# A change to a kernel

A Trainium2 kernel in raw Bass. Each change is traced through the code before it is run; then its result is given, and at the end why.

## The inputs

From the reference program:

~~~python
D_MODEL = 1024
BATCH = 1
SEQ = 128
DEPTH = 2
DEC_BATCH = 1
DEC_SEQ = 128
PAST_LEN = 128
GRID_W = 64
N_EVEN = (DEPTH + 1) // 2
N_ODD = DEPTH // 2
EPS = 1e-6
SSD_HEADS = 16
SSD_HEAD_DIM = 64
D_SSD = SSD_HEADS * SSD_HEAD_DIM
SSD_GROUPS = 2
SSD_STATE = 128
SSD_CONV = 5
SSD_CHUNK = 128
CONV_DIM = D_SSD + 2 * SSD_GROUPS * SSD_STATE
ATT_HEADS = 16
ATT_KV_HEADS = 4
ATT_REP = ATT_HEADS // ATT_KV_HEADS
ATT_HEAD_DIM = 64
D_ATT = ATT_HEADS * ATT_HEAD_DIM
ATT_KV_DIM = ATT_KV_HEADS * ATT_HEAD_DIM
WINDOW = 128
ATT_BLOCK = 128
ATT_SCALE = ATT_HEAD_DIM ** -0.5
ROPE_BASE = 10000.0
GLA_HEADS = 4
GLA_DK = D_MODEL // 2
GLA_DV = D_MODEL
GLA_HEAD_K = GLA_DK // GLA_HEADS
GLA_HEAD_V = GLA_DV // GLA_HEADS
GLA_LOWRANK = 16
GLA_GATE_NORM = 16.0
GLA_CHUNK = 64
N_EXPERT_GROUPS = 4
EXPERTS_PER_GROUP = 4
N_EXPERTS = N_EXPERT_GROUPS * EXPERTS_PER_GROUP
TOP_K = 2
D_EXPERT = 512
D_IN_EVEN = D_SSD + CONV_DIM + 2 * SSD_HEADS + D_ATT + 2 * ATT_KV_DIM
~~~

The reference program's inputs, by name, type and shape:

~~~text
x_prompt: float32 [1, 128, 1024]
x_sample: float32 [1, 128, 1024]
cache_k_attn: float32 [1, 1, 128, 4, 64]
cache_v_attn: float32 [1, 1, 128, 4, 64]
state_ssd_fwd: float32 [1, 1, 16, 64, 128]
state_ssd_bwd: float32 [1, 1, 16, 64, 128]
state_gla_fwd: float32 [1, 1, 4, 128, 256]
state_gla_bwd: float32 [1, 1, 4, 128, 256]
c: float32 [1, 1024]
c_ctx: float32 [1024]
w_ada: float32 [2, 1024, 6144]
b_ada: float32 [2, 6144]
norm_mix_w: float32 [2, 1024]
norm_ffn_w: float32 [2, 1024]
w_in_even: float32 [1, 1024, 4128]
conv_w: float32 [1, 5, 1536]
conv_b: float32 [1, 1536]
dt_bias_fwd: float32 [1, 16]
dt_bias_bwd: float32 [1, 16]
a_log_fwd: float32 [1, 16]
a_log_bwd: float32 [1, 16]
d_skip: float32 [1, 16]
ssd_norm_w: float32 [1, 1024]
attn_sink: float32 [1, 16]
w_out_even: float32 [1, 2048, 1024]
w_in_odd: float32 [1, 1024, 3104]
w_gk2_fwd: float32 [1, 16, 512]
b_gk_fwd: float32 [1, 512]
w_gk2_bwd: float32 [1, 16, 512]
b_gk_bwd: float32 [1, 512]
gla_norm_w: float32 [1, 256]
w_out_odd: float32 [1, 1024, 1024]
w_router_group: float32 [2, 1024, 4]
b_router_group: float32 [2, 4]
w_router_expert: float32 [2, 1024, 16]
b_router_expert: float32 [2, 16]
w_gate_exp: float32 [2, 16, 1024, 512]
w_up_exp: float32 [2, 16, 1024, 512]
w_down_exp: float32 [2, 16, 512, 1024]
final_norm_w: float32 [1024]
~~~

## The kernel

This version passes the check below. Parts that the changes do not touch are left out, as marked.

~~~python
from contextlib import ExitStack
import numpy as np
import concourse.bass as bass
from concourse import mybir
F32 = mybir.dt.float32
ACT = mybir.ActivationFunctionType
ALU = mybir.AluOpType
AX = mybir.AxisListType
P = 128
D = 1024
KT = D // P
T = 256
NS = 2
GRID_W = 64
EPS = 1e-6
HEADS, HP, NST = 16, 64, 128
CONV_TILES = 12
TAPS = 5
KVH = 4
SCALE = 0.125
LOWRANK = 16
GH, GK, GV, CH = 4, 128, 256, 64
GLA_SCALE = float(GK) ** -0.5
NE, FE = 16, 512
FT = FE // P
CHUNK = 2048
RING = 6
PER_EXPERT = 6
PAIRS = NE // 2
CAP = 64
PAIR_ORDER = [(a, c) for a in range(2) for c in range(4)] + [(a, c) for a in range(2) for c in (4, 5)]
assert 2 * PER_EXPERT % RING == 0 and RING >= PER_EXPERT
COMBOS = ((0, 0, 0), (0, 0, 1), (0, 1, 1), (0, 1, 0), (1, 0, 0), (1, 1, 1))
BADA, NMIX, NFFN = 0, 96, 112
CONVW, CONVB, SSDN, GLAN, FINN, CVEC, CCTX = 128, 188, 200, 208, 210, 218, 226
(IDENT, ONES, MEAN_D, MEAN_V, LE, GE, GT, LT, BLE, BGE, BGT, BLT, COS, SIN, ROT, IOTA) = range(16)
NCONST = 17
FAR = 1024.0
def constants():
    i = np.arange(P)
    k, m = i[:, None], i[None, :]
    c = np.zeros((NCONST, P, P), np.float32)
    same = (k // CH) == (m // CH)
    c[IDENT] = k == m
    c[ONES] = 1.0
    c[MEAN_D] = 1.0 / D
    c[MEAN_V] = 1.0 / GV
    c[LE], c[GE], c[GT], c[LT] = k <= m, k >= m, k > m, k < m
    for n, cond in ((BLE, k <= m), (BGE, k >= m), (BGT, k > m), (BLT, k < m)):
        c[n] = (cond & same) / 16.0
    c[IOTA], c[IOTA + 1] = m - FAR, m + P - FAR
    quarter = 16
    inv = (np.float32(10000.0) ** (-np.arange(quarter, dtype=np.float32) / np.float32(quarter))).astype(np.float32)
    d = i % 64
    pos = np.where(d[:, None] < 32, m // GRID_W, m % GRID_W).astype(np.float32)
    ang = (pos * inv[d % quarter][:, None]).astype(np.float32)
    c[COS], c[SIN] = np.cos(ang), np.sin(ang)
    for q in range(P):
        if q % 32 < quarter:
            c[ROT][q + quarter, q] = -1.0
        else:
            c[ROT][q - quarter, q] = 1.0
    return np.ascontiguousarray(c.transpose(1, 0, 2))
DTX, DTA, DTT, DTE, DTU, DTL, DT, TE, WS = 0, 64, 128, 192, 256, 320, 384, 448, 480
CBM = 512
MX, NEGM, RSUM, SNKD, SNKE, RINV = 0, 16, 32, 48, 64, 80
(LG, GMAX, OHG, GEX, EPR, EL, EMX, OH1, P2, M2, OH2, DEN, GPR, LOC, CMB, VAL, VMX, SEL, RK, CNT) = \
    (0, 40, 48, 56, 64, 96, 104, 120, 128, 136, 144, 152, 156, 160, 192, 224, 232, 256, 288, 320)
def build(nc, A, O):
    with ExitStack() as ctx:
        def sb(name, shape):
            return ctx.enter_context(nc.sbuf_tensor(name, shape, F32))
        sems = {}
        def S(name):
            if name not in sems:
                sems[name] = ctx.enter_context(nc.semaphore(name))
            return sems[name]
        ring = sb("ring", [P, RING, CHUNK])
        cst = sb("cst", [P, NCONST, P])
        xT = sb("xT", [P, KT, T])
        hT = sb("hT", [P, KT, T])
        rows = sb("rows", [P, 2, P])
        feat = sb("feat", [P, 2 * P])
        csilu = sb("csilu", [P, KT, NS])
        mods = sb("mods", [P, 2, 48, NS])
        rstd = sb("rstd", [P, GH, T])
        xpad = sb("xpad", [P, CONV_TILES, NS, P + TAPS - 1])
        xbc = sb("xbc", [P, CONV_TILES, T])
        zs = sb("zs", [P, KT, T])
        yatt = sb("yatt", [P, KT, T])
        qT = sb("qT", [P, KT, T])
        kv = sb("kv", [P, NS, 512])
        xtok = sb("xtok", [P, NS, D])
        btok = sb("btok", [P, 2 * P])
        wide = sb("wide", [P, 6, 2048])
        wdt = sb("wdt", [P, KT, 32])
        wlr = sb("wlr", [P, KT, 32])
        wr = sb("wr", [P, 2, KT, 20])
        br = sb("br", [P, 2, 20])
        dtb = sb("dtb", [P, 32])
        alog = sb("alog", [P, 32])
        dskb = sb("dskb", [P, HEADS])
        dsk = sb("dsk", [P, KT])
        sink = sb("sink", [P, HEADS])
        ckv = sb("ckv", [P, 2, 256])
        wg = sb("wg", [LOWRANK + 1, 2, 512])
        lr = sb("lr", [LOWRANK + 1, 2 * T])
        tiny = sb("tiny", [P, 1024])
        need = ctx.enter_context(nc.sbuf_tensor("need", [P, 2], mybir.dt.int32))
        pref = sb("pref", [P, 4])
        eps = sb("eps", [P, 1])
        ps = ctx.enter_context(nc.psum_tensor("ps", [P, 8, 512], F32))
        zero = rows[:, :, :].rearrange("p a b -> p (a b)")
        def C(n):
            return cst[:, n, :]
        def W(i):
            return wide[:, i, :]
# ... lines 118 to 121 left out
        U = xpf[:, 0:2048]
        KTC, KTL, KTP = xpf[:, 0:512], xpf[:, 512:1024], xpf[:, 1024:1536]
        QR, KR = xpf[:, 1536:2560], xpf[:, 2560:3072]
        ATT = xpf[:, 0:1024].rearrange("p (s h t) -> p s h t", s=NS, h=GH)
        ATB = xpf[:, 1024:2048].rearrange("p (s h t) -> p s h t", s=NS, h=GH)
        CT = W(0).rearrange("p (i t) -> p i t", i=PAIRS)
        DISP, DISW = W(2), W(3)
        HG = W(1)[:, 0:1024].rearrange("p (k c) -> p k c", k=KT)
        YS = W(1)[:, 1024:2048]
        HACT = W(4)[:, 0:512].rearrange("p (a f c) -> p a f c", a=2, f=FT)
        SIL = W(4)[:, 512:1024].rearrange("p (a f c) -> p a f c", a=2, f=FT)
        YT = W(5)[:, 0:1024].rearrange("p (m a c) -> p m a c", m=KT, a=2)
        O_HG = W(4)[:, 1024:1536].rearrange("p (k c) -> p k c", k=KT)
        O_ACT, O_SIL = (W(4)[:, c:c + 256].rearrange("p (f c) -> p f c", f=FT) for c in (1536, 1792))
        O_YT = W(5)[:, 1024:1536].rearrange("p (m c) -> p m c", m=KT)
        O_CT = W(5)[0:CAP, 1536:1792]
        O_DISP, O_DISW = W(5)[:, 1792:1920], W(5)[:, 1920:2048]
        O_YS = W(1)[0:CAP, 0:1024]
        def tk(s):
            return slice(s * P, (s + 1) * P)
        def heads(ap, n=HEADS):
            return ap.rearrange("p (h w) -> p h w", h=n)
        w_in = (A["w_in_even"][0], A["w_in_odd"][0])
        w_out = (A["w_out_even"][0], A["w_out_odd"][0])
        IN = ([1024 + 256 * i for i in range(6)] + [3616, 3872] + [2592 + 256 * i for i in range(4)]
# ... lines 147 to 150 left out
        pos, at = {}, 0
        for name, n in (("ada0", n_ada), ("in0", len(IN[0])), ("out0", n_out[0]), ("moe0", NE * PER_EXPERT),
                        ("ada1", n_ada), ("in1", len(IN[1])), ("out1", n_out[1]), ("moe1", NE * PER_EXPERT)):
            pos[name] = at
            at += n
        def slot(n, k):
            return ring[:, n % RING, :].rearrange("p (k n) -> p k n", k=k)
        def wait_landed(pe, n, rounds=0):
            pe.wait_ge(S(f"landed{n % RING}"), rounds * 16 + 16 * (n // RING + 1))
        def stepper(eng, name):
            count = [0]
            def step(ins):
                count[0] += 1
                ins.then_inc(S(name), 1)
                eng.wait_ge(S(name), count[0])
            return step
        def place(i, n):
            return (i % 2) * (n // 2) + i // 2
        def mm(pe, out, lhsT, rhs, first, last, shared=False):
            return pe.matmul(out, lhsT, rhs, start=first, stop=last, skip_group_check=shared)
        block = ctx.enter_context(nc.Block())
        @block.sync
        def _(sp):
            def load(n, src, k, rounds=0):
                sp.dma_start(slot(n, k), src).then_inc(S(f"landed{n % RING}"), 16)
            def wait_free(n, rounds=0):
                sp.wait_ge(S("slot_used"), rounds * RING + (n + 1 - RING))
            def ada(l, c, rounds):
                src = A["w_ada"][l].rearrange("(k p) n -> p k n", p=P)
                return src[:, :, bass.ds(rounds * (RING * 256) + c * 256, 256)]
            for l in range(2):
                base = pos[f"ada{l}"]
                for c in range(RING):
                    if base + c >= RING:
                        wait_free(base + c)
                    load(base + c, ada(l, c, 0), KT)
                with sp.Fori(1, n_ada // RING) as i:
                    for c in range(RING):
                        wait_free(base + c, i)
                        load(base + c, ada(l, c, i), KT)
                for j, c0 in enumerate(IN[l]):
                    wait_free(pos[f"in{l}"] + j)
                    load(pos[f"in{l}"] + j, w_in[l][:, c0:c0 + 256].rearrange("(k p) n -> p k n", p=P), KT)
                for j in range(n_out[l]):
                    wait_free(pos[f"out{l}"] + j)
                    load(pos[f"out{l}"] + j, w_out[l][256 * j:256 * j + 256, :].rearrange("(k p) n -> p k n", p=P), 2)
                base = pos[f"moe{l}"]
                wgu = [A[w][l].rearrange("e (k p) f -> p e k f", p=P) for w in ("w_gate_exp", "w_up_exp")]
                wd = A["w_down_exp"][l].rearrange("e (j k p) d -> p e j k d", p=P, k=2)
                def expert(e, c, n):
                    if c < 4:
                        src = wgu[c // 2][:, bass.ds(e, 1), :, (c % 2) * 256:(c % 2 + 1) * 256]
                        return slot(n, KT), src.rearrange("p a k f -> p (a k) f")
                    src = wd[:, bass.ds(e, 1), c - 4, :, :]
                    return slot(n, 2), src.rearrange("p a k d -> p (a k) d")
                with sp.Fori(0, PAIRS) as i:
                    for n, (a, c) in enumerate(PAIR_ORDER):
                        wait_free(base + n, i * (2 * PER_EXPERT // RING))
                        dst, src = expert(i * 2 + a, c, base + n)
                        sp.dma_start(dst, src).then_inc(S(f"landed{(base + n) % RING}"), 16)
                sp.wait_ge(S("need"), l + 1)
                most = sp.value_load(need[0:1, l:l + 1], min_val=0, max_val=T)
                with sp.If(most > CAP):
                    sp.wait_ge(S("slot_used"), base + NE * PER_EXPERT)
                    with sp.Fori(0, NE) as e:
                        with sp.Fori(1, T // CAP) as r:
                            it = e * (T // CAP - 1) + r
                            for c in range(PER_EXPERT):
                                sp.wait_ge(S(f"o{l}_used"), it * PER_EXPERT + (c + 1 - PER_EXPERT))
                                dst, src = expert(e, c, c)
                                sp.dma_start(dst, src).then_inc(S(f"o{l}_landed{c}"), 16)
            for s in range(NS):
                sp.wait_ge(S("y_tok"), 2 * s + 2)
                sp.dma_start(O[s][0], xtok[:, s, :]).then_inc(S("y_stored"), 16)
            sp.wait_ge(S("y_stored"), 32)
        O_STEPS = 6
        SMALL = 16 * (7 + 8 + 2 + 1 + 4)
        @block.gpsimd
        def _(pool):
            def load(dst, src):
                pool.dma_start(dst, src).then_inc(S("small_in"), 16)
            def spread(src, n):
                return src.rearrange("(a n) -> a n", a=1).broadcast_to([P, n])
            pool.memset(xpf, 0.0).then_inc(S("pad_zero"), 1)
            load(wdt[:, :, :], w_in[0][:, 2560:2592].rearrange("(k p) n -> p k n", p=P))
            load(dtb[:, 0:16], spread(A["dt_bias_fwd"][0], 16))
            load(dtb[:, 16:32], spread(A["dt_bias_bwd"][0], 16))
            load(alog[:, 0:16], spread(A["a_log_fwd"][0], 16))
            load(alog[:, 16:32], spread(A["a_log_bwd"][0], 16))
            load(dskb[:, :], spread(A["d_skip"][0], 16))
            load(sink[:, :], spread(A["attn_sink"][0], 16))
            for l in range(2):
                load(wr[:, l, :, 0:4], A["w_router_group"][l].rearrange("(k p) n -> p k n", p=P))
                load(wr[:, l, :, 4:20], A["w_router_expert"][l].rearrange("(k p) n -> p k n", p=P))
                load(br[:, l, 0:4], spread(A["b_router_group"][l], 4))
                load(br[:, l, 4:20], spread(A["b_router_expert"][l], 16))
            load(ckv[:, 0, :], A["cache_k_attn"][0, 0].rearrange("t h d -> t (h d)"))
            load(ckv[:, 1, :], A["cache_v_attn"][0, 0].rearrange("t h d -> t (h d)"))
            load(wlr[:, :, :], w_in[1][:, 3072:3104].rearrange("(k p) n -> p k n", p=P))
            load(wg[0:16, 0, :], A["w_gk2_fwd"][0])
            load(wg[0:16, 1, :], A["w_gk2_bwd"][0])
            load(wg[16:17, 0, :], A["b_gk_fwd"])
            load(wg[16:17, 1, :], A["b_gk_bwd"])
            pool.wait_ge(S("proj_free"), 8)
            pool.wait_ge(S("small_in"), SMALL)
            for n, keys in enumerate((kv[:, 0, 0:256], kv[:, 1, 0:256], ckv[:, 0, :])):
                pool.tensor_copy(W(5)[:, n * 512:(n + 1) * 512].rearrange("p (j a d) -> p j a d", j=KVH, a=2),
                                 keys.rearrange("p (j d) -> p j d", j=KVH)[:, :, None, :].broadcast_to([P, KVH, 2, 64])).then_inc(S("keys_twice"), 1)
            after = (0, 4, 8, 16)
            pool.wait_ge(S("dtA"), 1)
            pool.wait_ge(S("conv_done"), CONV_TILES)
            pool.wait_ge(S("consts_in"), 16)
            for n in range(4):
                if n:
                    pool.wait_ge(S("seg_raw"), after[n])
                a0 = DTA + 16 * n
                pool.tensor_tensor(heads(U), C(GE if n % 2 else LE)[:, None, :].broadcast_to([P, HEADS, P]),
                                   tiny[:, a0:a0 + 16][:, :, None].broadcast_to([P, HEADS, P]),
                                   ALU.mult).then_inc(S("U_ready"), 1)
        @block.tensor
        def _(pe):
            def used(ins):
                ins.then_inc(S("slot_used"), 1)
            def turn(out, in_, n=P):
                return pe.transpose(out, in_, cst[0:n, IDENT, 0:n])
            pe.wait_ge(S("consts_in"), 16)
            pe.wait_ge(S("rows_in"), 160)
            turn(ps[:, 0, 0:P], rows[:, 0, :])
            turn(ps[:, 0, P:P + 106], rows[0:106, 1, :], 106).then_inc(S("rows_turned"), 1)
# ... lines 280 to 284 left out
            def ada(l):
                if l == 0:
                    pe.wait_ge(S("csilu"), 2)
                with pe.Fori(0, n_ada // RING) as i:
                    for c in range(RING):
                        n = pos[f"ada{l}"] + c
                        wait_landed(pe, n, i)
                        for m in range(2):
                            for k in range(KT):
                                last = mm(pe, ps[:, 7, bass.ds(i * (4 * RING) + (4 * c + 2 * m), 2)],
                                          slot(n, KT)[:, k, m * P:(m + 1) * P], csilu[:, k, :], k == 0, k == KT - 1)
                        used(last)
            def norm(i):
                pe.wait_ge(S("sq"), i + 1)
                for k in range(KT):
                    last = mm(pe, ps[:, 0, 0:T], C(MEAN_D), hT[:, k, :], k == 0, k == KT - 1)
                last.then_inc(S("ss"), 1)
            def project(n, b, by_token):
                wait_landed(pe, n)
                for m in range(2):
                    for k in range(KT):
                        if by_token:
                            last = mm(pe, ps[:, b, m * T:(m + 1) * T], hT[:, k, tk(m)], slot(n, KT)[:, k, :], k == 0, k == KT - 1)
                        else:
                            last = mm(pe, ps[:, b, m * T:(m + 1) * T], slot(n, KT)[:, k, m * P:(m + 1) * P], hT[:, k, :], k == 0, k == KT - 1)
                used(last)
            def projections(l):
                done = 0 if l == 0 else len(IN[0])
                for j in range(len(IN[l])):
                    if done + j >= 4:
                        pe.wait_ge(S("proj_free"), done + j - 3)
                    project(pos[f"in{l}"] + j, 1 + j % 4, j in ((6, 7) if l == 0 else range(2, 8)))
            def out_project(l, src):
                for c in range(n_out[l]):
                    n = pos[f"out{l}"] + c
                    wait_landed(pe, n)
                    for k in range(2):
                        t = 2 * c + k
                        for m in range(KT):
                            last = mm(pe, ps[:, 4 + m // 2, (m % 2) * T:(m % 2 + 1) * T], slot(n, 2)[:, k, m * P:(m + 1) * P],
                                      src(t), t == 0 and m % 2 == 0, t == 2 * n_out[l] - 1, shared=True)
                    used(last)
# ... lines 327 to 519 left out
            def moe(l):
# ... lines 521 to 534 left out
                mm(pe, ps[:, 1, 32:48], C(ONES), sel[1], False, True).then_inc(S("rank_raw"), 1)
                for g in range(4):
                    if g == 1:
                        pe.wait_ge(S("rank_read"), l + 1)
                    for k in range(4):
                        last = turn(ps[:, g, k * P:(k + 1) * P], hT[:, (g % 2) * 4 + k, tk(g // 2)])
                    last.then_inc(S("htok_raw"), 1)
                pe.wait_ge(S("disp"), l + 1)
                for q in range(4):
                    pe.wait_ge(S("htok"), 4 * l + q + 1)
                    for i in range(4 * q, 4 * q + 4):
                        last = turn(ps[:, q, (i % 4) * P:(i % 4 + 1) * P], DISW[:, (i % 2) * D + (i // 2) * P:(i % 2) * D + (i // 2 + 1) * P])
                    last.then_inc(S("ct_raw"), 1)
                pe.wait_ge(S("ct"), 4 * l + 4)
                base = pos[f"moe{l}"]
                def gate_up(bank, x, n0, wait, mark, cap=CAP):
                    for c in range(4):
                        wait(n0 + c)
                        for m in range(2):
                            o = (c // 2) * FT * cap + (2 * (c % 2) + m) * cap
                            for k in range(KT):
                                last = mm(pe, ps[:, bank, o:o + cap], slot(n0 + c, KT)[:, k, m * P:(m + 1) * P], x[:, k, :], k == 0, k == KT - 1)
                        mark(last)
                def down(bank, x, n0, wait, mark, cap=CAP):
                    wait(n0)
                    wait(n0 + 1)
                    for m in range(KT):
                        for f in range(FT):
                            last = mm(pe, ps[:, bank, m * cap:(m + 1) * cap], slot(n0 + f // 2, 2)[:, f % 2, m * P:(m + 1) * P], x[:, f, :], f == 0, f == FT - 1)
                            if m == KT - 1 and f % 2:
                                mark(last)
                with pe.Fori(0, PAIRS) as i:
                    def wait(n):
                        wait_landed(pe, n, i * (2 * PER_EXPERT // RING))
                    done = i + (l * PAIRS)
                    for k in range(KT):
                        for s in range(NS):
                            last = mm(pe, ps[:, k // 4, (k % 4) * P:(k % 4 + 1) * P], xtok[:, s, k * P:(k + 1) * P],
                                      DISP[:, bass.ds(i * P + s * D, P)], s == 0, s == 1)
                    last.then_inc(S("gathered"), 1)
                    pe.wait_ge(S("hg"), done * 2 + 2)
                    for a in range(2):
                        gate_up(2 + a, HG[:, :, a * CAP:(a + 1) * CAP], base + 4 * a, wait, used)
                    for a in range(2):
                        pe.wait_ge(S("hact"), done * 2 + (a + 1))
                        down(2 + a, HACT[:, a], base + 8 + 2 * a, wait, used)
                    pe.wait_ge(S("yt"), done * 2 + 2)
                    for k in range(KT):
                        last = turn(ps[:, k // 4, (k % 4) * P:(k % 4 + 1) * P], YT[:, k].rearrange("p a c -> p (a c)"))
                    last.then_inc(S("ys_raw"), 1)
                    pe.wait_ge(S("ys"), done * 2 + 2)
                    for m in range(KT):
                        last = mm(pe, ps[:, 4 + m // 2, (m % 2) * T:(m % 2 + 1) * T], YS[:, m * P:(m + 1) * P],
                                  CT[:, bass.ds(i, 1), :], False, False, shared=True)
                    last.then_inc(S("scattered"), 1)
                pe.wait_ge(S("need"), l + 1)
                most = pe.value_load(need[0:1, l:l + 1], min_val=0, max_val=T)
                with pe.If(most > CAP):
                    pe.sem_inc(S(f"o{l}_used"), PER_EXPERT)
                    with pe.Fori(0, NE) as e:
                        with pe.Fori(1, T // CAP) as r:
                            it = e * (T // CAP - 1) + r
                            def wait(n):
                                pe.wait_ge(S(f"o{l}_landed{n % RING}"), it * 16)
                            def mark(ins):
                                ins.then_inc(S(f"o{l}_used"), 1)
                            pe.wait_ge(S(f"o{l}_v"), it * O_STEPS + (1 - O_STEPS))
                            for k in range(KT):
                                for s in range(NS):
                                    last = mm(pe, ps[:, 0, k * CAP:(k + 1) * CAP], xtok[:, s, k * P:(k + 1) * P],
                                              O_DISP[:, s * CAP:(s + 1) * CAP], s == 0, s == 1)
                            last.then_inc(S(f"o{l}_p"), 1)
                            for s in range(NS):
                                last = mm(pe, ps[0:CAP, 1, tk(s)], O_DISW[:, s * CAP:(s + 1) * CAP], C(IDENT), True, True)
                            last.then_inc(S(f"o{l}_p"), 1)
                            pe.wait_ge(S(f"o{l}_v"), it * O_STEPS + (3 - O_STEPS))
                            gate_up(2, O_HG, 0, wait, mark)
                            pe.wait_ge(S(f"o{l}_v"), it * O_STEPS + (4 - O_STEPS))
                            down(3, O_ACT, 4, wait, mark)
                            pe.wait_ge(S(f"o{l}_v"), it * O_STEPS + (5 - O_STEPS))
                            for k in range(KT):
                                last = mm(pe, ps[0:CAP, k // 4, (k % 4) * P:(k % 4 + 1) * P], O_YT[:, k, :], C(IDENT), True, True)
                            last.then_inc(S(f"o{l}_p"), 1)
                            pe.wait_ge(S(f"o{l}_v"), it * O_STEPS)
                            for m in range(KT):
                                last = mm(pe, ps[:, 4 + m // 2, (m % 2) * T:(m % 2 + 1) * T], O_YS[:, m * P:(m + 1) * P],
                                          O_CT, False, False, shared=True)
                            last.then_inc(S(f"o{l}_p"), 1)
            ada(0)
            norm(0)
            even()
            norm(1)
            moe(0)
            pe.wait_ge(S("x_ready"), 3)
            ada(1)
            norm(2)
            odd()
            norm(3)
            moe(1)
            norm(4)
            pe.wait_ge(S("h_ready"), 5)
            for g in range(4):
                for k in range(4):
                    last = turn(ps[:, 1 + g, k * P:(k + 1) * P], hT[:, (g % 2) * 4 + k, tk(g // 2)])
                last.then_inc(S("y_turned"), 1)
        @block.scalar
        def _(act):
            def load(dst, src, name):
                act.dma_start(dst, src).then_inc(S(name), 16)
            load(cst[:, :, :], A["consts"], "consts_in")
            for lo, src in ((BADA, A["b_ada"].rearrange("l (r p) -> (l r) p", p=P)),
                            (NMIX, A["norm_mix_w"].rearrange("l (r p) -> (l r) p", p=P)),
                            (NFFN, A["norm_ffn_w"].rearrange("l (r p) -> (l r) p", p=P)),
                            (CONVW, A["conv_w"][0].rearrange("t (r p) -> (t r) p", p=P)),
                            (CONVB, A["conv_b"][0].rearrange("(r p) -> r p", p=P)),
# ... lines 650 to 663 left out
            def norm(i):
                act.wait_ge(S("x_ready"), i + 1)
                if i == 3:
                    act.wait_ge(S("gla_stored"), 32)
                act.activation(hT[:, :, :], xT[:, :, :], ACT.Square).then_inc(S("sq"), 1)
                act.wait_ge(S("eps"), 1)
                act.wait_ge(S("ss"), i + 1)
                act.activation(rstd[:, 0, :], ps[:, 0, 0:T], ACT.Sqrt, bias=eps[:, :]).then_inc(S("rms"), 1)
# ... lines 672 to 756 left out
                         A[name][0, 0].rearrange("h k v -> k h v"), "s0_in")
                act.wait_ge(S("lr_raw"), 1)
                act.wait_ge(S("lr_ones"), 1)
                act.activation(lr[0:LOWRANK, :], ps[0:16, 0, :], ACT.Copy).then_inc(S("lr"), 1)
                for j in range(12):
                    act.wait_ge(S("slot_used"), pos["in1"] + j + 1)
                    b2 = ps[:, 1 + j % 4, :].rearrange("p (a t) -> p a t", a=2)
                    dst, f = ((qT[:, 2 * j:2 * j + 2, :], ACT.Copy) if j < 2 else
                              (kv[:, :, (j - 2) * 256:(j - 1) * 256], ACT.Copy) if j < 4 else
                              (xtok[:, :, (j - 4) * 256:(j - 3) * 256], ACT.Copy) if j < 8 else
                              (zs[:, 2 * (j - 8):2 * (j - 8) + 2, :], ACT.Silu))
                    act.activation(dst, b2, f).then_inc(S("proj_free"), 1)
                act.wait_ge(S("gate_abs"), 4)
                act.activation(W(1), W(1), ACT.Exp, scale=-1.0).then_inc(S("gate_exp"), 1)
                act.wait_ge(S("gate_exp"), 1)
                act.activation(W(1), W(1), ACT.Ln, bias=1.0).then_inc(S("gate_exp"), 1)
                act.wait_ge(S("g_ready"), 4)
                for c in range(4):
                    act.wait_ge(S("cs_raw"), c + 1)
                    act.activation(W(1)[:, c * 512:(c + 1) * 512], ps[:, c, :], ACT.Exp).then_inc(S("ecs"), 1)
                    act.activation(W(2)[:, c * 512:(c + 1) * 512], ps[:, c, :], ACT.Exp, scale=-1.0).then_inc(S("ecs"), 1)
                act.wait_ge(S("rest_raw"), 4)
                for c in range(4):
                    act.activation(W(0)[:, c * 512:(c + 1) * 512], ps[:, 4 + c, :], ACT.Exp).then_inc(S("kde"), 1)
                act.wait_ge(S("state"), 4)
                for d in range(2):
                    act.dma_start(O[6 + d][0, 0].rearrange("h k v -> k h v"),
                                  hTf[:, d * D:(d + 1) * D].rearrange("p (h v) -> p h v", h=GH)).then_inc(S("gla_stored"), 16)
                act.wait_ge(S("gy"), 2)
                act.activation(W(3), yaf, ACT.Square).then_inc(S("gsq"), 1)
                act.wait_ge(S("gss"), 1)
                act.activation(rstd[:, :, :].rearrange("p (b h) t -> p b (h t)", b=2), ps[:, 4:6, :], ACT.Sqrt, bias=eps[:, :]).then_inc(S("grms"), 1)
            def moe(l):
                act.wait_ge(S("g_sub"), l + 1)
                act.activation(tiny[:, GEX:GEX + 8], tiny[:, GEX:GEX + 8], ACT.Exp).then_inc(S("g_exp"), 1)
                act.wait_ge(S("e_sub"), l + 1)
                act.activation(tiny[:, EL:EL + 8], tiny[:, EL:EL + 8], ACT.Exp).then_inc(S("e_exp"), 1)
                for g in range(4):
                    act.wait_ge(S("htok_raw"), 4 * l + g + 1)
                    act.activation(xtok[:, g // 2, (g % 2) * 512:(g % 2 + 1) * 512], ps[:, g, :], ACT.Copy).then_inc(S("htok"), 1)
                for q in range(4):
                    act.wait_ge(S("ct_raw"), 4 * l + q + 1)
                    act.activation(W(0)[:, q * 512:(q + 1) * 512], ps[:, q, :], ACT.Copy).then_inc(S("ct"), 1)
                base = pos[f"moe{l}"]
                with act.Fori(0, PAIRS) as i:
                    done = i + (l * PAIRS)
                    act.wait_ge(S("gathered"), done + 1)
                    act.activation(W(1)[:, 0:512], ps[:, 0, :], ACT.Copy).then_inc(S("hg"), 1)
                    for a in range(2):
                        act.wait_ge(S("slot_used"), i * (2 * PER_EXPERT) + (base + 4 * a + 4))
                        act.activation(SIL[:, a], ps[:, 2 + a, 0:256].rearrange("p (f c) -> p f c", f=FT), ACT.Silu).then_inc(S("sil"), 1)
                    act.wait_ge(S("slot_used"), i * (2 * PER_EXPERT) + (base + 10))
                    act.activation(YT[:, :, 0, :], ps[:, 2, :].rearrange("p (m c) -> p m c", m=KT), ACT.Copy).then_inc(S("yt"), 1)
                    act.wait_ge(S("ys_raw"), done + 1)
                    act.activation(YS[:, 0:512], ps[:, 0, :], ACT.Copy).then_inc(S("ys"), 1)
                act.wait_ge(S("need"), l + 1)
                most = act.value_load(need[0:1, l:l + 1], min_val=0, max_val=T)
                with act.If(most > CAP):
                    with act.Fori(1, NE * (T // CAP - 1) + 1) as it:
                        act.wait_ge(S(f"o{l}_used"), it * PER_EXPERT + 4)
                        act.activation(O_SIL, ps[:, 2, 0:256].rearrange("p (f c) -> p f c", f=FT), ACT.Silu).then_inc(S(f"o{l}_a"), 1)
            norm(0)
            even()
            norm(1)
            moe(0)
            norm(2)
            odd()
            norm(3)
            moe(1)
            norm(4)
            for g in range(4):
                act.wait_ge(S("y_turned"), g + 1)
                act.activation(xtok[:, g // 2, (g % 2) * 512:(g % 2 + 1) * 512], ps[:, 1 + g, :], ACT.Copy).then_inc(S("y_tok"), 1)
            act.wait_ge(S("cache_stored"), 32)
        @block.vector
        def _(dve):
            step = stepper(dve, "dve_step")
            tt, ts, stt = dve.tensor_tensor, dve.tensor_scalar, dve.scalar_tensor_tensor
            def t2(c, n, s=NS):
                return tiny[:, c:c + s * n].rearrange("p (s n) -> p s n", s=s)
            dve.memset(eps[:, :], EPS).then_inc(S("eps"), 1)
            for i in range(4):
                dve.memset(pref[:, i:i + 1], float(4 - i)).then_inc(S("pref"), 1)
            dve.wait_ge(S("rows_turned"), 1)
            dve.memset(lr[:, :], 1.0).then_inc(S("lr_ones"), 1)
            dve.memset(zero, 0.0).then_inc(S("zeroed"), 1)
            dve.tensor_copy(feat[:, 0:234], ps[:, 0, 0:234]).then_inc(S("feat_ready"), 1)
            for g in range(4):
                dve.wait_ge(S("x_turned"), g + 1)
                step(dve.tensor_copy(xT[:, (g % 2) * 4:(g % 2) * 4 + 4, tk(g // 2)], ps[:, 1 + g, :].rearrange("p (k t) -> p k t", k=4)))
            dve.wait_ge(S("small_in"), SMALL)
            step(dve.tensor_copy(dsk[0:64, :], dskb[0:64, :].rearrange("p (i a) -> p a i", a=2)[:, 0, :]))
            dve.tensor_copy(dsk[64:128, :], dskb[64:128, :].rearrange("p (i a) -> p a i", a=2)[:, 1, :]).then_inc(S("x_ready"), 1)
            dve.wait_ge(S("x_ready"), 1)
            def ada(l):
                dve.wait_ge(S("slot_used"), pos[f"ada{l}"] + n_ada)
                b = BADA + 48 * l
                step(tt(mods[:, l], ps[:, 7, 0:96].rearrange("p (r s) -> p r s", s=NS),
                        feat[:, b:b + 48][:, :, None].broadcast_to([P, 48, NS]), ALU.add))
                for c, w in ((8, NMIX), (32, NFFN)):
                    step(stt(mods[:, l, c:c + 8], mods[:, l, c:c + 8], 1.0,
                             feat[:, w + 8 * l:w + 8 * l + 8][:, :, None].broadcast_to([P, 8, NS]), ALU.add, ALU.mult))
            def norm(i):
                dve.wait_ge(S("rms"), i + 1)
                step(dve.reciprocal(rstd[:, 0, :], rstd[:, 0, :]))
                step(tt(hT[:, :, :], xT[:, :, :], rstd[:, 0:1, :].broadcast_to([P, KT, T]), ALU.mult))
                if i == 4:
                    for k in range(KT):
                        last = ts(hT[:, k, :], hT[:, k, :], feat[:, FINN + k:FINN + k + 1], None, ALU.mult)
                        if k < KT - 1:
                            step(last)
                else:
                    l, c = i // 2, 24 * (i % 2)
                    for k in range(KT):
                        for s in range(NS):
# ... lines 872 to 876 left out
            def residual(l, c, count):
                for k in range(KT):
                    for s in range(NS):
                        last = stt(xT[:, k, tk(s)], ps[:, 4 + k // 2, (k % 2) * T + s * P:(k % 2) * T + (s + 1) * P],
                                   mods[:, l, c + k, s:s + 1], xT[:, k, tk(s)], ALU.mult, ALU.add)
                        if (k, s) != (KT - 1, 1):
                            step(last)
                last.then_inc(S("x_ready"), 1)
                dve.wait_ge(S("x_ready"), count)
# ... lines 886 to 981 left out
                    def eo(c):
                        return tiny[:, c:c + nh].rearrange("p (a i) -> p a i", a=2)
# ... lines 984 to 1013 left out
                    def h4(i):
                        return W(i)[:, c * 512:(c + 1) * 512].rearrange("p (h t) -> p h t", h=GH)
# ... lines 1016 to 1064 left out
            def first_of_max(dst, src, mx):
                p4 = pref[:, None, :].broadcast_to([P, NS, 4])
                step(tt(t2(VAL, 4), src, mx.broadcast_to([P, NS, 4]), ALU.is_equal))
                step(tt(t2(VAL, 4), t2(VAL, 4), p4, ALU.mult))
                step(dve.tensor_reduce(tiny[:, VMX:VMX + 2], t2(VAL, 4), AX.X, ALU.max))
                step(tt(dst, t2(VAL, 4), t2(VMX, 1).broadcast_to([P, NS, 4]), ALU.is_equal))
            def moe(l):
# ... lines 1072 to 1083 left out
                step(dve.tensor_reduce(tiny[:, EMX:EMX + 2], t2(EL, 4), AX.X, ALU.max))
                tt(t2(EL, 4), t2(EL, 4), t2(EMX, 1).broadcast_to([P, NS, 4]), ALU.subtract).then_inc(S("e_sub"), 1)
                dve.wait_ge(S("g_exp"), l + 1)
                step(dve.tensor_reduce(tiny[:, GPR:GPR + 2], t2(GEX, 4), AX.X, ALU.add))
                step(dve.reciprocal(tiny[:, GPR:GPR + 2], tiny[:, GPR:GPR + 2]))
                dve.wait_ge(S("e_exp"), l + 1)
                step(dve.tensor_reduce(tiny[:, EMX:EMX + 2], t2(EL, 4), AX.X, ALU.max))
                first_of_max(t2(OH1, 4), t2(EL, 4), t2(EMX, 1))
                step(stt(t2(P2, 4), t2(OH1, 4), -2.0, t2(EL, 4), ALU.mult, ALU.add))
                step(dve.tensor_reduce(tiny[:, M2:M2 + 2], t2(P2, 4), AX.X, ALU.max))
                first_of_max(t2(OH2, 4), t2(P2, 4), t2(M2, 1))
                step(tt(tiny[:, DEN:DEN + 2], tiny[:, EMX:EMX + 2], tiny[:, M2:M2 + 2], ALU.add))
                step(dve.reciprocal(tiny[:, DEN:DEN + 2], tiny[:, DEN:DEN + 2]))
                step(tt(tiny[:, DEN:DEN + 2], tiny[:, DEN:DEN + 2], tiny[:, GPR:GPR + 2], ALU.mult))
                step(tt(t2(OH1, 4), t2(OH1, 4), t2(OH2, 4), ALU.add))
                step(tt(t2(LOC, 4), t2(OH1, 4), t2(EL, 4), ALU.mult))
                step(tt(t2(LOC, 4), t2(LOC, 4), t2(DEN, 1).broadcast_to([P, NS, 4]), ALU.mult))
                for s in range(NS):
                    step(tt(tiny[:, CMB + 16 * s:CMB + 16 * s + 16].rearrange("p (g e) -> p g e", g=4),
                            tiny[:, OHG + 4 * s:OHG + 4 * s + 4][:, :, None].broadcast_to([P, 4, 4]),
                            tiny[:, LOC + 4 * s:LOC + 4 * s + 4][:, None, :].broadcast_to([P, 4, 4]), ALU.mult))
                    last = tt(tiny[:, SEL + 16 * s:SEL + 16 * s + 16].rearrange("p (g e) -> p g e", g=4),
                              tiny[:, OHG + 4 * s:OHG + 4 * s + 4][:, :, None].broadcast_to([P, 4, 4]),
                              tiny[:, OH1 + 4 * s:OH1 + 4 * s + 4][:, None, :].broadcast_to([P, 4, 4]), ALU.mult)
                    if s == 0:
                        step(last)
                last.then_inc(S("sel"), 1)
                dve.wait_ge(S("sel"), l + 1)
                dve.wait_ge(S("rank_raw"), l + 1)
                step(stt(tiny[:, RK:RK + 32], tiny[:, SEL:SEL + 32], -FAR, ps[:, 1, 0:32], ALU.mult, ALU.add))
                dve.tensor_reduce(tiny[:, CNT:CNT + 1], ps[:, 1, 32:48], AX.X, ALU.max).then_inc(S("rank_read"), 1)
                dve.wait_ge(S("rank_read"), l + 1)
                dve.tensor_copy(need[:, l:l + 1], tiny[:, CNT:CNT + 1]).then_inc(S("need"), 1)
                for s in range(NS):
                    d3 = DISP[:, s * D:(s + 1) * D].rearrange("p (e c) -> p e c", e=NE)
                    step(tt(d3, cst[:, IOTA, None, 0:CAP].broadcast_to([P, NE, CAP]),
                            tiny[:, RK + 16 * s:RK + 16 * s + 16][:, :, None].broadcast_to([P, NE, CAP]), ALU.is_equal))
                    last = tt(DISW[:, s * D:(s + 1) * D].rearrange("p (e c) -> p e c", e=NE), d3,
                              tiny[:, CMB + 16 * s:CMB + 16 * s + 16][:, :, None].broadcast_to([P, NE, CAP]), ALU.mult)
                    if s == 0:
                        step(last)
                last.then_inc(S("disp"), 1)
                base = pos[f"moe{l}"]
                with dve.Fori(0, PAIRS) as i:
                    done = i + (l * PAIRS)
                    dve.wait_ge(S("gathered"), done + 1)
                    dve.tensor_copy(W(1)[:, 512:1024], ps[:, 1, :]).then_inc(S("hg"), 1)
                    for a in range(2):
                        dve.wait_ge(S("sil"), done * 2 + (a + 1))
                        tt(HACT[:, a], SIL[:, a], ps[:, 2 + a, 256:512].rearrange("p (f c) -> p f c", f=FT), ALU.mult).then_inc(S("hact"), 1)
                    dve.wait_ge(S("slot_used"), i * (2 * PER_EXPERT) + (base + 12))
                    dve.tensor_copy(YT[:, :, 1, :], ps[:, 3, :].rearrange("p (m c) -> p m c", m=KT)).then_inc(S("yt"), 1)
                    dve.wait_ge(S("ys_raw"), done + 1)
                    dve.tensor_copy(YS[:, 512:1024], ps[:, 1, :]).then_inc(S("ys"), 1)
                dve.wait_ge(S("scattered"), PAIRS * (l + 1))
                dve.wait_ge(S("need"), l + 1)
                most = dve.value_load(need[0:1, l:l + 1], min_val=0, max_val=T)
                with dve.If(most > CAP):
                    with dve.Fori(0, NE) as e:
                        with dve.Fori(1, T // CAP) as r:
                            it = e * (T // CAP - 1) + r
                            rk = tiny[:, RK:RK + 32].rearrange("p (s e) -> p s e", s=NS)[:, :, bass.ds(e, 1)]
                            cw = tiny[:, CMB:CMB + 32].rearrange("p (s e) -> p s e", s=NS)[:, :, bass.ds(e, 1)]
                            iota = cst[:, IOTA:IOTA + 2, :].rearrange("p a b -> p (a b)")[:, bass.ds(r * CAP, CAP)]
                            dp, dw = (x.rearrange("p (s c) -> p s c", s=NS) for x in (O_DISP, O_DISW))
                            tt(dp, iota[:, None, :].broadcast_to([P, NS, CAP]), rk.broadcast_to([P, NS, CAP]), ALU.is_equal).then_inc(S(f"o{l}_d"), 1)
                            dve.wait_ge(S(f"o{l}_d"), it)
                            tt(dw, dp, cw.broadcast_to([P, NS, CAP]), ALU.mult).then_inc(S(f"o{l}_v"), 1)
                            dve.wait_ge(S(f"o{l}_p"), it * 4 + (1 - 4))
                            dve.tensor_copy(O_HG, ps[:, 0, :].rearrange("p (k c) -> p k c", k=KT)).then_inc(S(f"o{l}_v"), 1)
                            dve.wait_ge(S(f"o{l}_p"), it * 4 + (2 - 4))
                            dve.tensor_copy(O_CT, ps[0:CAP, 1, 0:T]).then_inc(S(f"o{l}_v"), 1)
                            dve.wait_ge(S(f"o{l}_a"), it)
                            tt(O_ACT, O_SIL, ps[:, 2, 256:512].rearrange("p (f c) -> p f c", f=FT), ALU.mult).then_inc(S(f"o{l}_v"), 1)
                            dve.wait_ge(S(f"o{l}_used"), it * PER_EXPERT + PER_EXPERT)
                            dve.tensor_copy(O_YT, ps[:, 3, :].rearrange("p (m c) -> p m c", m=KT)).then_inc(S(f"o{l}_v"), 1)
                            dve.wait_ge(S(f"o{l}_p"), it * 4 + (3 - 4))
                            dve.tensor_copy(O_YS, ps[0:CAP, 0:2, :].rearrange("p a b -> p (a b)")).then_inc(S(f"o{l}_v"), 1)
                            dve.wait_ge(S(f"o{l}_p"), it * 4)
                residual(l, 40, 2 * l + 3)
            ada(0)
            norm(0)
            even()
            norm(1)
            moe(0)
            ada(1)
            norm(2)
            odd()
            norm(3)
            moe(1)
            norm(4)
_INS = ['x_prompt', 'x_sample', 'cache_k_attn', 'cache_v_attn', 'state_ssd_fwd', 'state_ssd_bwd', 'state_gla_fwd',
        'state_gla_bwd', 'c', 'c_ctx', 'w_ada', 'b_ada', 'norm_mix_w', 'norm_ffn_w', 'w_in_even', 'conv_w', 'conv_b',
        'dt_bias_fwd', 'dt_bias_bwd', 'a_log_fwd', 'a_log_bwd', 'd_skip', 'ssd_norm_w', 'attn_sink', 'w_out_even',
        'w_in_odd', 'w_gk2_fwd', 'b_gk_fwd', 'w_gk2_bwd', 'b_gk_bwd', 'gla_norm_w', 'w_out_odd', 'w_router_group',
        'b_router_group', 'w_router_expert', 'b_router_expert', 'w_gate_exp', 'w_up_exp', 'w_down_exp', 'final_norm_w']
_OUTS = [(1, 128, 1024), (1, 128, 1024), (1, 1, 128, 4, 64), (1, 1, 128, 4, 64), (1, 1, 16, 64, 128), (1, 1, 16, 64, 128),
         (1, 1, 4, 128, 256), (1, 1, 4, 128, 256)]
def kernel(**inputs):
    import concourse.bacc as _bacc
    from concourse.bass_utils import run_bass_kernel_spmd as _run
    nc = _bacc.Bacc("TRN2", target_bir_lowering=False, num_devices=1)
    arrays, args = {}, {}
    for name in _INS:
        a = np.ascontiguousarray(inputs[name])
        arrays[f"in_{name}_dram"] = a
        args[name] = nc.dram_tensor(f"in_{name}_dram", a.shape, F32, kind="ExternalInput").ap()
    arrays["in_consts_dram"] = constants()
    args["consts"] = nc.dram_tensor("in_consts_dram", (P, NCONST, P), F32, kind="ExternalInput").ap()
    outs = [nc.dram_tensor(f"out_{i}_dram", shape, F32, kind="ExternalOutput").ap() for i, shape in enumerate(_OUTS)]
    build(nc, args, outs)
    r = _run(nc, [arrays], core_ids=[0])
    return tuple(r.results[0][f"out_{i}_dram"] for i in range(len(_OUTS)))
~~~

## The check

Each version is built for the chip and then run in the instruction-level simulator with its race detector on. The run must end, and the outputs must be finite and agree with the reference within bounds. A version can fail by a data race, a semaphore race, a deadlock, NaN or inf, wrong values, a read of memory that it has not written, or a refusal by the build. The simulator fills memory that was never written with NaN and refuses most reads of bytes that still belong to an earlier tile. The race detector takes semaphore waits and drains, with what follows from them, as order. Queue order serves between TensorE's matmuls and transposes, except in the row-tile case below; on another engine it does not order a compute instruction's write after an earlier compute instruction's read, whatever the distance. It also counts as data races, when nothing orders them, two engines on one PSUM bank and 32-partition quadrant, reads included; two matmuls from different row tiles of one tiling mode into one bank and quadrant; and two Pool instructions in which different Q7 cores both read or both write the same 16 partitions, the cores being counted from each operand's start partition. A wait on an engine's compute instruction covers its earlier compute instructions. Most reads of SBUF or PSUM bytes last written under another tensor's name are refused, padding included.

## Change 1, to the kernel above

~~~diff
--- before.py
+++ after.py
@@ -48,7 +48,7 @@
     c[LE], c[GE], c[GT], c[LT] = k <= m, k >= m, k > m, k < m
     for n, cond in ((BLE, k <= m), (BGE, k >= m), (BGT, k > m), (BLT, k < m)):
         c[n] = (cond & same) / 16.0
-    c[IOTA], c[IOTA + 1] = m - FAR, m + P - FAR
+    c[IOTA], c[IOTA + 1] = m - FAR - 40, m + P - FAR - 40
     quarter = 16
     inv = (np.float32(10000.0) ** (-np.arange(quarter, dtype=np.float32) / np.float32(quarter))).astype(np.float32)
     d = i % 64
@@ -210,7 +210,7 @@
                         sp.dma_start(dst, src).then_inc(S(f"landed{(base + n) % RING}"), 16)
                 sp.wait_ge(S("need"), l + 1)
                 most = sp.value_load(need[0:1, l:l + 1], min_val=0, max_val=T)
-                with sp.If(most > CAP):
+                with sp.If(most > 20):
                     sp.wait_ge(S("slot_used"), base + NE * PER_EXPERT)
                     with sp.Fori(0, NE) as e:
                         with sp.Fori(1, T // CAP) as r:
@@ -589,7 +589,7 @@
                     last.then_inc(S("scattered"), 1)
                 pe.wait_ge(S("need"), l + 1)
                 most = pe.value_load(need[0:1, l:l + 1], min_val=0, max_val=T)
-                with pe.If(most > CAP):
+                with pe.If(most > 20):
                     pe.sem_inc(S(f"o{l}_used"), PER_EXPERT)
                     with pe.Fori(0, NE) as e:
                         with pe.Fori(1, T // CAP) as r:
@@ -811,7 +811,7 @@
                     act.activation(YS[:, 0:512], ps[:, 0, :], ACT.Copy).then_inc(S("ys"), 1)
                 act.wait_ge(S("need"), l + 1)
                 most = act.value_load(need[0:1, l:l + 1], min_val=0, max_val=T)
-                with act.If(most > CAP):
+                with act.If(most > 20):
                     with act.Fori(1, NE * (T // CAP - 1) + 1) as it:
                         act.wait_ge(S(f"o{l}_used"), it * PER_EXPERT + 4)
                         act.activation(O_SIL, ps[:, 2, 0:256].rearrange("p (f c) -> p f c", f=FT), ACT.Silu).then_inc(S(f"o{l}_a"), 1)
@@ -1138,7 +1138,7 @@
                 dve.wait_ge(S("scattered"), PAIRS * (l + 1))
                 dve.wait_ge(S("need"), l + 1)
                 most = dve.value_load(need[0:1, l:l + 1], min_val=0, max_val=T)
-                with dve.If(most > CAP):
+                with dve.If(most > 20):
                     with dve.Fori(0, NE) as e:
                         with dve.Fori(1, T // CAP) as r:
                             it = e * (T // CAP - 1) + r
~~~

### Trace

1. Hunks in order.
   - `constants()`: both IOTA planes drop by 40, so `cst[:, IOTA:IOTA+2]` holds c − 1064 for c = 0..255.
   - SP: the overflow branch opens at `most > 20`. It touches `ring`, `o{l}_landed*`, `o{l}_used`.
   - PE: same threshold; banks 0–7, `o{l}_used`, `o{l}_p`.
   - ACT: same threshold; bank 2, `O_SIL`, `o{l}_a`.
   - DVE: same threshold; `O_*` regions, `o{l}_d`, `o{l}_v`.

2. IOTA. `RK` is `SEL * -FAR` plus the raw rank, so a selected token of rank q holds q − 1024. The main pass compares with `cst[:, IOTA, None, 0:CAP]`, −1064..−1001, so column c = q + 40 and ranks 0..23 are served. Overflow reads `bass.ds(r * CAP, CAP)` for r = 1, 2, 3, columns 64..255, ranks 24..215. Unselected tokens hold ranks of 0 or more and never match. All values are small exact integers. The rank matmuls are partly left out; whether ranks start at 0 or 1, a maximum of 20 fits the main pass. Only a count above about 216 would lose tokens, which the printed lines cannot rule out.

3. Is the branch taken? With distinct top-two choices, 256 tokens make 512 selections over 16 experts, so some expert has at least 32. `most` is the maximum count, and 32 > 20. All four engines read the same `need[0:1, l:l + 1]` after `wait_ge(S("need"), l + 1)`, so they agree. The branch runs in both layers.

4. Overflow counters. `it = e * 3 + r` gives 1, 2, ..., 48, and ACT's `Fori(1, 49)` matches. DVE adds six to `o_v` per trip. PE waits 1, 3, 4, 5, 6 at it = 1; 139, 141, 142, 143, 144 at it = 24; 283, 285, 286, 287, 288 at it = 48. PE adds four to `o_p`; DVE waits 1, 2, 3, 4 at it = 1 and 189..192 at it = 48. No cycle: `pe.sem_inc(S(f"o{l}_used"), PER_EXPERT)` lets the first six loads go, and PE waits `o_landed >= it * 16`.

5. Do PSUM readers collide within a trip? Bank 0 is read for `O_HG` while PE writes bank 1; banks 0 and 1 are rewritten only after `o_v` step 5. ACT reads bank 2 after `it * PER_EXPERT + 4`, the fourth gate/up mark, and DVE reads it after `o_a >= it`. Bank 3 is read after all six marks. The next trip begins after `o_p >= it * 4` and new `o_v`. These close.

6. SBUF within a trip. `O_DISP` is rewritten only after DVE has waited for `it * 4`, reached by PE's scatter, which itself follows DVE's earlier steps; `o_d` separates `dp` from `dw`. `O_SIL` is rewritten after this trip's gate marks, hence after the previous `O_ACT`. `O_YS` overlaps `HG`, whose readers ended before DVE's `scattered` wait. No fault there.

7. Ring slots inside the branch. SP waits `o_used >= it * 6 + (c - 5)`. For it = 1 this is 1..6, met by the initial six. For it = 2, c = 0 it is 7, the first trip's slot 0 mark. For it = 48, c = 5 it is 288, which is 6 + 47 * 6. Reuse between trips is closed.

8. What guards the ring after trip 48? SP's last overflow statement is the c = 5 `dma_start`; nothing then waits for 294, the final mark. At l = 1, SP runs `wait_free(base + c)`: `slot_used >= pos["ada1"] + c - 5`. At the start of the branch SP already waited `slot_used >= base + NE * PER_EXPERT`, which equals `pos["ada1"]`. Thus all six waits, pos − 5 through pos, already hold. Overflow uses `mark`, incrementing only `o{l}_used`, never `slot_used`.

9. Consequence. SP issues six `w_ada[1]` loads into all six ring slots while trip 48's weights may still be landing and PE has yet to read them. PE's `gate_up(2, O_HG, 0, wait, mark)` and `down(3, O_ACT, 4, wait, mark)` read those bytes. Does SP queue order help? The Trainium skill's DMA page says that two DMAs through the same engine are not ordered in their writes, and only the completion semaphore orders them. Nor can queue order cover PE's later reads. SP waits for neither `o0_landed*` nor the final `o0_used`. The suspicion stands.

10. Layer 1 has no later ring load, so it lacks this overlap.

11. The certain fault is unordered ring access when layer 0 leaves overflow: ada1 DMA writes against trip 48's DMA writes and PE reads. Overwritten weights could also yield wrong values, but the race detector concerns the access itself. The shifted ranks and the trip counters stay consistent. The forecast is a data race.

Verdict before the run: it fails with a data race (chance of passing: 7 in 100).

### Result

The version failed with a data race.

~~~text
RaceCondition: Single-core race (core 0)
WRITE(ring) without proper synchronization with prior op WRITE(ring) that updates o0_landed0 to 768, but this WRITE only waited on o0_landed0 >= 752. Both are SDMA packets (numbered per (queue, engine) ring, over the whole run, in the order their producers registered them): prior is packets on HWDGE queue of SP (qSPDynamicHW) engines 0,1,2,3,4,5,6,7,8,9,10,11,12,13,14,15 (#426 on engine 0); current is packets on HWDGE queue of SP (qSPDynamicHW) engines 0,1,2,3,4,5,6,7,8,9,10,11,12,13,14,15 (#432 on engine 0): same ring (engine 0), but no packet from #426 up to (not including) #432 carries DMB  [cut]
Prior Instruction I-282 :  SP DMACopy out=[dt.float32@ring_set:[[12288, 128], [256, 8], [1, 256]], R64[SP_bcreg0_lo:SP_bcreg0_hi]] in=[dt.float32@in_w_gate_exp_dram_set:R[SP_tmp_280][[512, 128], [65536, 8], [1, 256]], R64[SP_bcreg0_lo:SP_bcreg0_hi]] queue=qSPDynamicHW mode=Copy oob_is_err=True cce_op=AluOpType.bypass single_packet=False ant_dge_precooked=True  update:S[o0_landed0]+=16
Current Instruction I-316 :  SP DMACopy wait:S[slot_used]>=139 out=[dt.float32@ring_set:[[12288, 128], [256, 8], [1, 256]]] in=[dt.float32@in_w_ada_dram_set+6291456:[[6144, 128], [786432, 8], [1, 256]]] queue=qSPDynamicHW mode=Copy oob_is_err=True cce_op=AluOpType.bypass single_packet=False ant_dge_precooked=True  update:S[landed0]+=16
~~~

## Trying a fix

Steps 8 and 9 found this. I-282 is the overflow load of slot 0, and its last run takes `o0_landed0` to 768 (48 * 16). I-316 is the first `w_ada[1]` load. The 752 (47 * 16) known to SP is trip 47's count, implied by its last wait, `o0_used >= 288`. The message is cut after DMB. The repair must make SP wait for the last mark, 294, before leaving the branch.

~~~diff
--- before.py
+++ after.py
@@ -220,4 +220,5 @@
                                 dst, src = expert(e, c, c)
                                 sp.dma_start(dst, src).then_inc(S(f"o{l}_landed{c}"), 16)
+                    sp.wait_ge(S(f"o{l}_used"), (NE * (T // CAP - 1) + 1) * PER_EXPERT)
             for s in range(NS):
                 sp.wait_ge(S("y_tok"), 2 * s + 2)
~~~

The new wait asks for (48 + 1) * 6 = 294, exactly the initial six plus 48 * 6 marks, so it ends. Each final mark follows PE's wait for 768 and its reads of that slot, so both the DMA writes and the reads precede the ada1 loads. PE needs no later SP load to finish trip 48, so no cycle arises. The remaining risk is a fault in layer 1 or in the outputs that this race hid. Chance of passing: 88 in 100.

The patched version passed the check.

The run confirms that waiting for 294 closes the race and that the branch ends in both layers; the patched version was not run on a chip. The patch cures the fault and keeps the whole change. It gives up a per-slot overlap: slot 0 could be refilled after mark 289, but now waits for the last mark. In layer 1 the wait protects no ring load, since none follows.

## Why change 1 failed

The deciding rule, in the message and the Trainium skill's DMA page, is that one ring does not order two DMAs' writes. SP therefore needs a wait that follows the last trip.

The unguarded exit stands in the passing kernel too; there the branch under `most > CAP` was likely not taken, since entering it in layer 0 leads to the same pair. A chip could multiply with overwritten weights (not run).

The trace in hindsight. Steps 8 and 9 decided it, and both hold.

Step 2 left two doubts: the rank base, in left-out lines, and counts above about 216. The patched version keeps the shifted planes and passes, so neither did harm on the tested inputs; since step 2 finds that either base fits, the run does not show which base the left-out lines give. It also supports the counter checks of steps 4 to 7. The second effect named, wrong values from overwritten weights, is removed by the same wait; no run shows it.

To carry over. When a change makes a rarely taken branch run, and that branch reuses a shared buffer with its own semaphores, check that its last trip is waited for before the code after it refills the buffer under the main path's semaphore.
